# A change to a kernel

A Trainium2 kernel in Tile. Each change is traced through the code before it is run; then its result is given, and at the end why.

## The inputs

From the reference program:

~~~python
D_MODEL = 1024
BATCH = 1
SEQ = 512
DEPTH = 2
DEC_BATCH = 1
DEC_SEQ = 256
PAST_LEN = 128
GRID_W = 64
N_EVEN = (DEPTH + 1) // 2
N_ODD = DEPTH // 2
S5_WIDTH = D_MODEL // 2
S5_GROUP = 16
S5_GROUPS = S5_WIDTH // S5_GROUP
S5_STATE = 64
DT_MIN = 1e-3
DT_MAX = 1e-1
NA_HEAD_DIM = 64
NA_HEADS = (D_MODEL // 2) // NA_HEAD_DIM
NA_WIDTH = NA_HEADS * NA_HEAD_DIM
NA_ROWS_MAX = 8
NA_COLS = 16
EVEN_IN = S5_WIDTH + 3 * NA_WIDTH
EVEN_MIX = S5_WIDTH + NA_WIDTH
GQA_HEAD_DIM = 64
GQA_HEADS = D_MODEL // GQA_HEAD_DIM
GQA_KV_HEADS = GQA_HEADS // 4
GQA_GROUP = GQA_HEADS // GQA_KV_HEADS
WINDOW = 128
BLOCK = 128
ODD_IN = (GQA_HEADS + 2 * GQA_KV_HEADS) * GQA_HEAD_DIM
ODD_MIX = GQA_HEADS * GQA_HEAD_DIM
T5_BUCKETS = 32
T5_MAX_DIST = 128
D_FF = 2816
RMS_EPS = 1e-6
NEG_INF = -1e30
kernel_name = 'hybrid_s5_natten_swa_encoder'
~~~

The reference program's inputs, by name, type and shape:

~~~text
x_prompt: float32 [1, 512, 1024]
x_sample: float32 [1, 256, 1024]
norm_ffn: float32 [2, 2, 1024]
w_ffn_gate: float32 [2, 2, 1024, 2816]
w_ffn_up: float32 [2, 2, 1024, 2816]
w_ffn_down: float32 [2, 2, 2816, 1024]
norm_mix: float32 [2, 1024]
w_in_even: float32 [1, 1024, 2048]
s5_lam_re: float32 [1, 2, 32, 64]
s5_lam_im: float32 [1, 2, 32, 64]
s5_log_dt: float32 [1, 2, 32]
s5_b_re: float32 [1, 2, 32, 64, 16]
s5_b_im: float32 [1, 2, 32, 64, 16]
s5_c_re: float32 [1, 2, 32, 16, 64]
s5_c_im: float32 [1, 2, 32, 16, 64]
s5_d: float32 [1, 512]
s5_w_glu: float32 [1, 512, 512]
s5_b_glu: float32 [1, 512]
na_rpb: float32 [1, 8, 15, 31]
w_out_even: float32 [1, 1024, 1024]
w_in_odd: float32 [1, 1024, 1536]
gqa_sink: float32 [1, 16]
w_out_odd: float32 [1, 1024, 1024]
t5_table: float32 [32, 16]
norm_final: float32 [1024]
~~~

## The kernel

This version passes the check below. Parts that the changes do not touch are left out, as marked.

~~~python
# ... lines 1 to 6 stand in the diff
from concourse import mybir
from concourse.masks import make_identity
F32 = mybir.dt.float32
F32R = mybir.dt.float32r
I32 = mybir.dt.int32
AF = mybir.ActivationFunctionType
# ... lines 13 to 15 left out
P = 128
DM = 1024
KM = DM // P
NP, NS = 512, 256
NT = NP + NS
DFF = 2816
NF = DFF // P
# ... lines 23 to 27 left out
NCH = NT // CH
NCP = NP // CH
G = 32
TILES = [4, 5, 0, 1, 2, 3]
# ... lines 32 to 37 left out
class Trunk:
    def __init__(self, ctx, tc, a, y_p, y_s):
        self.tc, self.nc, self.a, self.y_p, self.y_s = tc, tc.nc, a, y_p, y_s
        nc = self.nc
        self.cp = ctx.enter_context(tc.tile_pool(name="cp", bufs=1))
        self.xp = ctx.enter_context(tc.tile_pool(name="xp", bufs=1))
        self.wp = ctx.enter_context(tc.tile_pool(name="wp", bufs=1))
        self.pp = ctx.enter_context(tc.tile_pool(name="pp", bufs=8, space=PSUM))
        self.dp = ctx.enter_context(tc.tile_pool(name="dp", bufs=1, space=DRAM))
        self.ident = self.cp.tile([P, P], F32, name="ident")
        make_identity(nc, self.ident)
        warm = self.cp.tile([P, 1], F32, name="one")
        nc.vector.memset(warm, 1.0)
        nc.scalar.activation(warm, warm, AF.Sqrt)
        self.one = warm
        self.x = [self.xp.tile([P, DM], F32, name=f"x{t}", tag=f"x{t}") for t in range(6)]
        self.queue = deque()
        self.look = 4
        self.stream = self.weights()
    def warm(self, after):
        w = self.cp.tile([P, 1], F32, tag="warm", name="warm", bufs=2)
        self.nc.scalar.activation(w, after, AF.Sqrt, bias=self.one, scale=0.0)
    def ps(self):
        return self.pp.tile([P, 512], F32, tag="ps", name="ps")
    def raw(self, src=None):
        r = self.wp.tile([P, 1024], F32, tag="raw", name="raw", bufs=7)
        if src is not None:
            self.nc.sync.dma_start(r, src)
        return r
    def big(self, shape, dt=F32, name="big"):
        return self.wp.tile(shape, dt, tag="big", name=name, bufs=9)
    def split(self, hl, lo, src):
        nc = self.nc
# ... lines 71 to 77 stand in the diff
        v = self.nc.vector
        def block(n, *at):
            r = self.raw(self.a[n][at])
# ... lines 81 to 97 stand in the diff
            v.tensor_add(s1, a21, a22)
            v.tensor_sub(a21, a11, a21)
# ... lines 100 to 130 stand in the diff
        yield from fast(0)
        for f in [0, 1, 2, 3] + [4 + e + h for h in range(4) for e in (8, 0, 4)]:
            yield from block("w_in_even", f)
        yield from out("w_out_even", 1, 0)
        for f in range(2):
            yield from block("s5_wg", f)
        for kb, half in ((1, 1), (0, 0), (0, 1)):
            yield from out("w_out_even", kb, half)
        yield from fast(1)
        yield from fast(2)
        for f in (8, 9):
            yield from block("w_in_odd", f)
        for e in range(2):
            yield from block("w_v_odd", e)
        for f in range(8):
            yield from block("w_in_odd", f)
        for kb, half in ((0, 0), (0, 1), (1, 0), (1, 1)):
            yield from out("w_out_odd", kb, half)
        yield from fast(3)
    def fetch(self, n):
        while len(self.queue) < n:
            w = next(self.stream, None)
            if w is None:
                return
            self.queue.append(w)
    def take(self, *key):
        self.fetch(1)
        k, w = self.queue.popleft()
        assert k == key, (k, key)
        self.fetch(self.look)
        return w
    def norm_half(self, t, out):
        ss = self.cp.tile([P, 4], F32, tag="ss", name="ss", bufs=6)
        self.nc.scalar.activation(out[:, 0:512], self.x[t][:, 0:512], AF.Square, accum_out=ss[:, 0:1])
        self.nc.gpsimd.tensor_scalar(ss[:, 1:2], ss[:, 0:1], 1.0 / DM, EPS, ALU.mult, ALU.add)
        return ss
    def norm_rows(self, t, gb, out, ss, parts=1):
        nc = self.nc
        nc.scalar.activation(out[:, 512:1024], self.x[t][:, 512:1024], AF.Square, accum_out=ss[:, 2:3])
        nc.scalar.activation(ss[:, 3:4], ss[:, 2:3], AF.Sqrt, bias=ss[:, 1:2], scale=1.0 / DM)
        nc.vector.reciprocal(ss[:, 0:1], ss[:, 3:4])
        for e in range(parts):
            c = slice(e * DM // parts, (e + 1) * DM // parts)
            nc.vector.scalar_tensor_tensor(out[:, c], self.x[t][:, c], ss[:, 0:1], gb[:, c], ALU.mult, ALU.mult)
    def gain(self, row):
        gb = self.raw()
        self.nc.sync.dma_start(gb, row.partition_broadcast(P))
        return gb
    def gemm(self, o, w, act, k0, n, kk=range(KM), last=KM - 1):
        for k in kk:
            for j, i in ((0, 0), (0, 1), (1, 0)):
                self.nc.tensor.matmul(o, w[k // 4][:, j, k % 4 * P : (k % 4 + 1) * P], act[i][k // 4][:, k % 4, k0 : k0 + n],
                                      start=k == 0 and (j, i) == (0, 0), stop=k == last and (j, i) == (1, 0))
    def ffn(self, q, norm, tail, extra=None):
        nc = self.nc
        v = nc.vector
        B = norm.B
        H = NT // 2
# ... lines 189 to 198 stand in the diff
                for k in range(4):
                    for j, i in ((0, 0), (0, 1), (1, 0)):
# ... lines 201 to 263 stand in the diff
            rest = norm.rest()
            for s in (norm.turn, g[0], u[0], norm.turn, g[1], u[1], g1[0], u1[0], g1[1], u1[1]):
                s()
            next(rest)
            for z in zip(g[2:], u[2:]):
                if z[0] is not g[2]:
                    next(rest, None)
                for s in z:
# ... lines 272 to 306 stand in the diff
        def step(n):
            if not st:
                if tail:
                    self.warm(act(0, 3)[:, NP - 1 : NP].bitcast(F32))
                    st["t"] = tail()
                st["w"] = [self.take(name, half, 2 * kb + e // 2, e % 2) for e in range(4)]
            t = TILES[n]
            o = self.ps()
            m = 0
            for k in range(4):
                for j, i in ((0, 0), (1, 0), (0, 1)):
                    nc.tensor.matmul(o, act(i, k)[:, t * P : (t + 1) * P], st["w"][k][:, j], start=m == 0, stop=m == 11)
                    m += 1
            xs = self.x[t][:, half * 512 : (half + 1) * 512]
            nc.vector.tensor_add(xs, o, xs)
            if tail:
                st["t"].before(t)
                st["t"].after(t)
        return [lambda n=n: step(n) for n in range(6)]
    def fgemm(self, f, hn, evac, norm=None, kk=KM):
        st = {}
        def part(n, k0, m, ks):
            if not st:
                st["w"] = [self.take(*z) for z in f]
            if ks[0] == 0:
                st["o"] = self.ps()[:, 0:m]
            self.gemm(st["o"], st["w"], hn, k0, m, ks, kk - 1)
            if ks[-1] == kk - 1:
                evac(st["o"], k0, m)
            if n == 0 and norm:
                norm.finish()
        h = kk // 2
        return [lambda: part(0, NP, NS, range(kk)), lambda: part(1, 0, NP, range(h)), lambda: part(2, 0, NP, range(h, kk))]
    def s5_matrices(self, pool, spare):
# ... lines 341 to 347 left out
        keep = [self.raw(), pool.tile([P, 480], F32, name="s5k")]
        R = [self.raw(), spare]
        class Room:
            def __init__(self, *tiles):
                self.at = [[t, 0] for t in tiles]
            def __call__(self, shape=(P, G)):
                n = math.prod(shape[1:])
                r = next(r for r in self.at if r[1] + n <= r[0].shape[1])
# ... lines 356 to 358 left out
                return z.rearrange(f"p ({names}) -> p {names}", **dict(zip("abcde", shape[1:]))) if len(shape) > 2 else z
# ... lines 360 to 391 left out
        (t, k, r, r2), sn, cs = tmp, sm(), sm()
# ... lines 393 to 440 left out
        v.tensor_scalar(ai2[:, 0], abi, -1.0, None, ALU.mult)
# ... lines 442 to 452 left out
        for h in range(2):
            s = slice(16 * h, 16 * h + 16)
            for e in range(2):
# ... lines 456 to 458 left out
                v.tensor_scalar(a8[:, 1, h, e], bi, (-1.0, 1.0)[e], None, ALU.mult)
# ... lines 460 to 475 left out
        def start(q):
            gs = slice(2 * q, 2 * q + 2)
            b, c = bc[q % 2][:, 0], bc[q % 2][:, 1]
            if q + 1 < G // 2:
                load(q + 1)
            pb_ = lambda z, r: z[:, r, gs, :].unsqueeze(3).to_broadcast(shp)
            cb_ = lambda z: z.unsqueeze(2).to_broadcast(shp)
            gp = nc.gpsimd
            n1, n2 = (w1e[:, e * 64 : (e + 1) * 64].rearrange("p (r g c) -> p r g c", r=2, g=2) for e in range(2))
            crb, cib = (z[:, gs].unsqueeze(2).to_broadcast([P, 2, 16]) for z in (cr, ci))
# ... lines 486 to 506 stand in the diff
            c = bc[q % 2][:, 1]
            pt = self.ps()
            w1f = w1.rearrange("p g r t c -> p (g r t c)")
            for e in range(4):
                nc.tensor.transpose(pt[:, e * P : (e + 1) * P], w1f[:, e * P : (e + 1) * P], self.ident)
            nc.scalar.copy(w1e, pt)
            pe, pf = self.ps(), self.ps()
# ... lines 514 to 522 left out
            nc.scalar.copy(ee[:, 0:128], pe[0:64, 0:128])
            nc.scalar.copy(ee[:, 128:240], pf[0:64, 0:112])
            v.scalar_tensor_tensor(ee[:, 112:128], eye, dsk[:, q : q + 1], ee[:, 112:128], ALU.mult, ALU.add)
# ... lines 526 to 529 left out
        load(0)
        for q in range(G // 2 + 1):
            if q:
                finish(q - 1)
                yield
# ... lines 535 to 543 stand in the diff
        yield
    def mixer0(self, norm, tail):
        nc, a = self.nc, self.a
        hn, big = norm.hn, self.big
        Ud = self.dp.tile([CH, G // 8, P, NCH], F32, name="Ud")
        Yd = self.dp.tile([CH, G // 8, P, NCH], F32, name="Yd")
        with ExitStack() as ctx:
            mp = ctx.enter_context(self.tc.tile_pool(name="mix0", bufs=1))
            uT = big([P, 4, CH, NCH], name="uT")
            for f in range(4):
                def evac(o, k0, n, f=f):
                    c0 = k0 // CH
                    nc.scalar.copy(uT[:, f, :, c0 : c0 + n // CH].rearrange("p t n -> p n t"), o.rearrange("p (n t) -> p n t", t=CH))
                weave(self.fgemm(two("w_in_even", f), hn, evac, norm if f == 0 else None))
                nc.sync.dma_start(Ud[:, f].rearrange("t p n -> p t n"), uT[:, f])
            U = big([P, G, NCH], name="U")
# ... lines 560 to 562 left out
            qT, vT = (big([P, 4, NT], name=n) for n in ("qT", "vT"))
            def qkv(h):
                z = {}
                def one(e):
                    def evac(o, k0, n):
                        if e not in z:
                            z[e] = self.raw()[:, :NT] if e else qT[:, h]
                        r = RP if k0 == 0 else RS
                        nc.scalar.activation(z[e][:, k0 : k0 + n].rearrange("p (c r) -> p r c", r=r), o.rearrange("p (r c) -> p r c", r=r),
                                             AF.Copy, scale=GQ if e == 0 else 1.0)
                    return self.fgemm(two("w_in_even", 4 + 4 * e + h), hn, evac)
                def turn():
                    vt = [vT[:, h % 2 * 2 + e].rearrange("p (b n) -> p b n", n=P) for e in range(2)]
                    for e, b in enumerate(range(0, len(NA_V), 3)):
                        pt = self.ps()[:, : 3 * P].rearrange("p (b n) -> p b n", n=P)
                        blk = NA_V[b : b + 3]
                        for c, (k0, nk) in enumerate(blk):
                            nc.tensor.transpose(pt[:nk, c], z[2][:, k0 : k0 + nk], self.ident)
                        o = vt[e // 2][:, e % 2 * 3 : e % 2 * 3 + len(blk)]
                        if all(nk == P for _, nk in blk):
                            nc.scalar.copy(o, pt)
                        else:
                            for c, (_, nk) in enumerate(blk):
                                nc.scalar.copy(o[:nk, c], pt[:nk, c])
                    qs[h] = z[0], z[1], [vt[c // 6][:, c % 6] for c in range(len(NA_V))]
                return one(2) + one(0) + one(1) + [turn]
            def na(h):
                ps, os = {}, {}
                def scores(t):
                    q, k, vt = qs[h]
                    q0, nq, k0, nk = NA_Q[t]
                    s = [self.ps() for _ in range(2)]
                    bi = self.raw()[:, 0:512].rearrange("p (e n) -> p e n", e=2)
                    nc.sync.dma_start(bi[:, :, :nk], a["na_bp"][h, t] if nk == 256 else a["na_bs"][h, t - 4])
                    p = mp.tile([P, 2, 256], F32, tag="nap", name="nap", bufs=2)
                    st = mp.tile([P, 2, 16, 2], F32, tag="nast", name="nast", bufs=4).rearrange("p a b c -> p (a b c)")[:, :6]
# ... lines 599 to 649 left out
            S = []
# ... lines 651 to 666 left out
            def scan(i):
                n = 2 if i < NCH - NCP - 1 else 1
                at = lambda z, j: z[:, :, :, j : j + (n - 1) * NCP + 1 : NCP]
                t1 = [mp.tile([P, 2, 16, 2], F32, tag="t1" if h else "nast", name="t1", bufs=1 if h else 4)[:, :, :, :n] for h in range(2)]
                t2 = [mp.tile([P, 2, 16, 2], F32, tag=f"t2{h}", name="t2", bufs=1)[:, :, :, :n] for h in range(2)]
# ... lines 672 to 678 left out
            def outputs(b):
                if b % 8 == 0:
                    mts[0] = self.raw(self.Md[:, b : b + 8].rearrange("p g n -> p (g n)"))
                w2 = self.raw(self.W2d[:, b : b + 4].rearrange("p g n -> p (g n)"))
                Sh, gb = S[b // 16], b % 16
                s2 = self.raw()[:, : 8 * NCH].rearrange("p (r g n) -> p r g n", r=2, g=4)
                nc.scalar.copy(s2[0:64], Sh[0:64, :, gb : gb + 4])
                nc.vector.tensor_copy(s2[64:P, :, :, 0:NCP], Sh[64:P, :, gb : gb + 4, NCP - 1 :: -1])
                nc.vector.tensor_copy(s2[64:P, :, :, NCP:NCH], Sh[64:P, :, gb : gb + 4, NCH - 1 : NCP - 1 : -1])
                o = self.ps()[:, 0 : 4 * NCH].rearrange("p (g n) -> p g n", g=4)
                for e in range(4):
                    nc.tensor.matmul(o[:, e], mts[0][:, (b % 8 + e) * P : (b % 8 + e + 1) * P], U[:, b + e], start=True, stop=False)
                    for r in range(2):
                        nc.tensor.matmul(o[:, e], w2[:, e * 256 + r * P : e * 256 + (r + 1) * P], s2[:, r, e], start=False, stop=r == 1)
                nc.scalar.copy(U[:, b : b + 4], o)
# ... lines 694 to 702 left out
            ob, gl = ([big([P, 4, NT], F32R, name=f"{n}{i}") for i in range(2)] for n in ("ob", "gl"))
            def part(h):
                z = qs[h][0]
                for z0, n, r in ((0, NP, RP), (NP, NS, RS)):
                    src = z[:, z0 : z0 + n].rearrange("p (c r) -> p r c", r=r)
                    hi, lo = (w[:, h, z0 : z0 + n].rearrange("p (r c) -> p r c", r=r) for w in ob)
                    self.split(hi, lo, src)
# ... lines 710 to 714 left out
            cs.insert(4, lambda: send(0))
            weave(na(3), cs, [lambda h=h: part(h) for h in range(3)])
            part(3)
            send(1)
            yT = big([P, 4, CH, NCH], name="yT")
            g = big([P, 4, NT], name="g")
            for f in range(4):
                nc.sync.dma_start(yT[:, f], Yd[:, f].rearrange("t p n -> p t n"))
                nc.scalar.activation(g[:, f].rearrange("p (n t) -> p n t", t=CH), yT[:, f].rearrange("p t n -> p n t"), AF.Gelu_apprx_tanh)
                self.split(gl[0][:, f], gl[1][:, f], g[:, f])
# ... lines 725 to 727 left out
            yl = [big([P, 4, NT], F32R, name=f"yl{i}") for i in range(2)]
            def gate(f):
                ya = {}
                def evac(o, k0, n):
                    if not ya:
                        ya[0] = self.raw()[:, :NT]
                    sg = ya[0][:, k0 : k0 + n]
                    nc.scalar.activation(sg, o, AF.Sigmoid, bias=bg[:, f : f + 1])
                    nc.vector.tensor_mul(sg, sg, g[:, f, k0 : k0 + n])
                    self.split(yl[0][:, f, k0 : k0 + n], yl[1][:, f, k0 : k0 + n], sg)
                return self.fgemm([("s5_wg", f // 2, f % 2)], [[z] for z in gl], evac, None, 4)
# ... lines 739 to 745 stand in the diff
    def mixer1(self, norm, tail):
        nc, a = self.nc, self.a
        hn = norm.hn
        with ExitStack() as ctx:
            mp = ctx.enter_context(self.tc.tile_pool(name="mix1", bufs=1))
            sk = mp.tile([P, 2, 16], F32, name="sk", tag="sk")
            nc.sync.dma_start(sk[:, 0], a["gqa_sink"])
            nc.vector.tensor_scalar(sk[:, 1], sk[:, 0], -1.0, None, ALU.mult)
            kk = self.big([P, 4, NT], F32R, name="kk")
            V = mp.tile([P, 6, 256], F32, name="V", tag="V")
            halves = slice(0, 64), slice(64, P)
            second = [mp.tile([P, 2, 4, P], F32R, tag=f"ql{i}", name="ql") for i in range(2)]
            for z in second:
                nc.gpsimd.memset(z.bitcast(F32), 0.0)
            pt6, turn = self.big([P, 6, 512], name="pt"), [0]
            qT = [self.big([P, 4, NT], name=f"qT{m}") for m in range(2)]
            def block(f, out, scale):
                def evac(o, k0, n):
                    nc.scalar.activation(out[:, k0 : k0 + n], o, AF.Copy, scale=scale)
                return self.fgemm(two("w_in_odd", f), hn, evac)
# ... lines 766 to 770 left out
            def biases(m):
                z = self.big([P, 8, 384], name="gb")
                nc.sync.dma_start(z, a["gqa_bias"][m])
                return z
            def keys(m):
                def evac(o, k0, n):
                    for e in range(2):
                        r, x = halves[e], halves[1 - e]
                        z = kk[:, 2 * m + e, k0 : k0 + n]
                        nc.scalar.copy(z[r], o[r])
                        nc.vector.tensor_sub(z[x], o[r], z[r].bitcast(F32))
                return self.fgemm(two("w_in_odd", 8 + m), hn, evac, norm if m == 0 else None)
            def att(m, store):
# ... lines 784 to 790 stand in the diff
                        nc.vector.tensor_sub(lo[r, e], q[r], hh[r, e].bitcast(F32))
                        if e:
                            nc.scalar.copy(hh[halves[0], 1], q[r])
                        else:
                            nc.gpsimd.tensor_copy(hh[halves[1], 0], hh[r, 0].bitcast(F32))
                    qq[t] = hh, lo
                def scores(u):
# ... lines 798 to 806 left out
                    st = mp.tile([P, 20], F32, tag="st", name="st", bufs=4)
                    mn, sm, es, rv, tm = (st[:, 4 * e : 4 * e + 4] for e in range(5))
                    ps = []
                    hh = (2 * m + par) * 4
                    for h2 in range(2):
                        p = self.raw()[:, : 2 * 384].rearrange("p (e n) -> p e n", e=2)
                        for e in range(2):
                            h = 2 * h2 + e
                            s = self.ps()
# ... lines 816 to 818 left out
                            nc.vector.tensor_tensor_reduce(p[:, e, :n], s[:, :n], bias[0][:, par * 4 + h, c0 : c0 + n], -1.0,
                                                           sk[:, 1, hh + h : hh + h + 1], ALU.add, ALU.min, mn[:, h : h + 1])
                            nc.scalar.activation(p[:, e, :n], p[:, e, :n], AF.Exp, bias=mn[:, h : h + 1], scale=-1.0, accum_out=sm[:, h : h + 1])
                        ps.append(p)
                    nc.vector.tensor_add(tm, mn, sk[:, 0, hh : hh + 4])
# ... lines 824 to 826 left out
                    for h in range(4):
                        z = ps[h // 2][:, h % 2, :n]
                        nc.vector.tensor_scalar(z, z, rv[:, h : h + 1], None, ALU.mult)
                    pend[u] = ps
                def values(u):
                    (t, kt, nk, c0), par = blocks[u // 2], u % 2
                    ps = pend.pop(u)
                    out = []
                    for j in range(nk):
                        pt = self.ps()
                        for h in range(4):
                            nc.tensor.transpose(pt[:, h * P : (h + 1) * P], ps[h // 2][:, h % 2, j * P : (j + 1) * P], self.ident)
                        z = pt6[:, turn[0] % 6]
                        turn[0] += 1
                        nc.scalar.copy(z, pt)
# ... lines 842 to 845 left out
                    o = self.ps()
# ... lines 847 to 862 left out
            for t in TILES:
                o = self.ps()[:, 0:256]
# ... lines 865 to 868 left out
                nc.scalar.copy(V[:, t], o)
            bias0 = biases(0)
            for f in range(4):
                weave(block(f, qT[0][:, f], GQ))
            def keep(t, o):
                nc.scalar.copy(qT[0][:, :, t * P : (t + 1) * P], o)
            weave([s for f in range(4) for s in block(4 + f, qT[1][:, f], GQ)], att(0, keep))
            ob = [[self.big([P, 4, NT], F32R, name=f"ob{m}{i}") for i in range(2)] for m in range(2)]
            for t in TILES:
                self.split(*(w[:, :, t * P : (t + 1) * P] for w in ob[0]), qT[0][:, :, t * P : (t + 1) * P])
            def store(t, o):
                self.split(*(w[:, :, t * P : (t + 1) * P] for w in ob[1]), o)
            act = [lambda i, k, m=m: ob[m][i][:, k] for m in range(2)]
            self.look = 2
            weave([s for half in range(2) for s in self.out_pass("w_out_odd", 0, half, act[0])], att(1, store))
            weave(self.out_pass("w_out_odd", 1, 0, act[1]))
            weave(self.out_pass("w_out_odd", 1, 1, act[1], tail))
    def run(self, upto=99):
        nc, a = self.nc, self.a
        rows = [("norm_ffn", 0), ("norm_mix", 0), ("norm_ffn", 1), ("norm_ffn", 2), ("norm_mix", 1), ("norm_ffn", 3)][:upto]
        def load(t):
            src = a["x_prompt"][t * P : (t + 1) * P, :] if t < 4 else a["x_sample"][(t - 4) * P : (t - 3) * P, :]
            nc.sync.dma_start(self.x[t], src)
        fast = (0, 2, 3, 5)
        def make(k):
            if k == len(rows):
                return NormOut(self, a["norm_final"][0])
            return (NormS if k in fast else NormT)(self, a[rows[k][0]][rows[k][1]])
# ... lines 897 to 902 left out
        for t in TILES:
            self.norm.before(t)
            self.norm.after(t)
        def tail(k):
            def first_use():
                self.norm = make(k)
                return self.norm
            return first_use
        stages = [lambda n, t: self.ffn(0, n, t, self.s5_matrices), self.mixer0, lambda n, t: self.ffn(1, n, t),
                  lambda n, t: self.ffn(2, n, t), self.mixer1, lambda n, t: self.ffn(3, n, t)]
        for k, s in enumerate(stages[:upto]):
            s(self.norm, tail(k + 1))
def weave(main, *sides):
    done = [0] * len(sides)
    for i, m in enumerate(main):
        m()
        for k, s in enumerate(sides):
# ... lines 920 to 925 stand in the diff
    def __init__(self, k, row):
        self.k, self.gb = k, k.gain(row)
    def before(self, t):
        self.o = self.k.raw()
        self.ss = self.k.norm_half(t, self.o)
    def after(self, t):
        k, o = self.k, self.o
        k.norm_rows(t, self.gb, o, self.ss, 2)
        dst = k.y_p[t * P : (t + 1) * P, :] if t < 4 else k.y_s[(t - 4) * P : (t - 3) * P, :]
        for e in range(2):
            c = slice(e * 512, (e + 1) * 512)
            k.nc.sync.dma_start(dst[:, c], o[:, c])
class NormT:
    late = 2
    def __init__(self, k, row):
        self.k, self.gb = k, k.gain(row)
        self.pend = []
        self.room()
    def room(self):
        self.k.look = 2
        self.hn = [[self.k.big([P, 4, NT], F32R, name=f"hn{i}{h}") for h in range(2)] for i in range(2)]
    def before(self, t):
        self.xs = self.k.raw()
        self.ss = self.k.norm_half(t, self.xs)
    def after(self, t):
        self.k.norm_rows(t, self.gb, self.xs, self.ss)
        self.pend.append((t, self.xs))
        if len(self.pend) > self.late:
            self.turn()
    def turn(self):
        k = self.k
        t, xs = self.pend.pop(0)
        pts = [k.ps() for _ in range(2)]
        for b in range(2):
            for c in range(4):
                k.nc.tensor.transpose(pts[b][:, c * P : (c + 1) * P], xs[:, (4 * b + c) * P : (4 * b + c + 1) * P], k.ident)
        self.keep(t, *(z.rearrange("p (c n) -> p c n", c=4) for z in pts))
    def keep(self, t, *pts):
        for b in range(2):
            self.k.split(*(h[b][:, :, t * P : (t + 1) * P] for h in self.hn), pts[b])
# ... lines 966 to 972 stand in the diff
        self.C = []
    def new(self, *zz):
        for z in zz:
            self.B[z] = self.k.big([P, 2, 4, NT // 2], F32R, name=f"b{z}")
    def hi(self, z, n, src):
        self.k.nc.scalar.copy(self.B[z][:, 0, :, n * P : (n + 1) * P], src)
    def lo(self, z, n, src):
        h, o = (self.B[z][:, i, :, n * P : (n + 1) * P] for i in range(2))
        self.k.nc.vector.tensor_sub(o, src, h.bitcast(F32))
    def keep(self, t, b1, b2):
        k, v = self.k, self.k.nc.vector
        copy = k.nc.scalar.copy
        n = TILES.index(t)
        if n == 0:
            self.B = {}
            self.new("11", "21")
            self.S = [k.big([P, 6, 4, P], name="S1")]
        s1 = self.S[0]
        if n < 3:
            for z, s, b in (("11", s1[:, n], b1), ("21", s1[:, 3 + n], b2)):
                self.hi(z, n, b)
                copy(s, b)
# ... lines 995 to 997 left out
        if n == 0:
            self.new("t1", "t2")
            self.S.append(k.big([P, 6, 4, P], name="S2"))
        if n % 2 == 0:
            self.c = k.raw().rearrange("p (h c n) -> p h c n", h=2, c=4)
        s2 = self.S[1]
        self.C.append(self.c[:, n % 2])
        v.tensor_sub(s1[:, n], b1, s1[:, n])
        v.tensor_sub(s2[:, n], b2, s1[:, n])
        copy(s2[:, 3 + n], b1)
        copy(self.C[n], b2)
        self.hi("t2", n, s2[:, n])
        self.hi("t1", n, s1[:, n])
    def rest(self):
        v = self.k.nc.vector
        s1, s2 = self.S
        for n in range(3):
            v.tensor_sub(s1[:, 3 + n], s1[:, 3 + n], s2[:, n])
            self.lo("t2", n, s2[:, n])
        yield
        for n in range(3):
            self.lo("t1", n, s1[:, n])
        yield
        def part(z, src):
            self.new(z)
# ... lines 1023 to 1035 stand in the diff
    half, exact = 16, 8
    n = np.abs(rel)
    nf = np.maximum(n, 1).astype(np.float32)
    large = exact + (np.log(nf / np.float32(exact)) / np.float32(math.log(128 / exact)) * np.float32(half - exact)).astype(np.int32)
    large = np.minimum(large, half - 1)
    return np.where(rel > 0, half, 0) + np.where(n < exact, n, large)
# ... lines 1042 to 1049 left out
def _layout(i):
# ... lines 1051 to 1056 left out
    for k, n in (("w_gate", "w_ffn_gate"), ("w_up", "w_ffn_up")):
        o[k] = c(i[n].reshape(4, KM, P, NF, P).transpose(0, 3, 2, 1, 4)).reshape(4, NF, P, DM)
    o["w_down"] = c(i["w_ffn_down"].reshape(4, NF, P, DM))
# ... lines 1060 to 1071 left out
    pb, pc = ([i[f"s5_{z}_{e}"][0].transpose(p) for e in ("re", "im")] for z, p in (("b", (0, 2, 1, 3)), ("c", (0, 3, 1, 2))))
# ... lines 1073 to 1080 left out
    take = lambda t: rpb[:, _na_index(t)].reshape(4, 2, P, -1).transpose(0, 2, 1, 3)
    o["na_bp"] = c(np.stack([take(t) for t in range(4)], axis=1))
    o["na_bs"] = c(np.stack([take(t) for t in range(4, 6)], axis=1))
    rel = np.arange(384)[None, :] - P - np.arange(P)[:, None]
    idx = np.where(np.abs(rel) <= 128, _t5_bucket(rel), 32)
    tab = np.concatenate([i["t5_table"], np.full((1, 16), NEG, f)], axis=0)
    o["gqa_bias"] = c(tab[idx].reshape(P, 384, 2, 8).transpose(2, 0, 3, 1))
    o["gqa_sink"] = c(np.repeat(i["gqa_sink"], P, axis=0))
    return o
def kernel(**inputs):
# ... lines 1091 to 1097 stand in the diff
    with tile.TileContext(nc) as tc, ExitStack() as ctx:
        Trunk(ctx, tc, aps, y_p, y_s).run()
    r = _run(nc, [{f"in_{k}": z for k, z in arrays.items()}], core_ids=[0])
    got = r.results[0]
    return got["y_p"].reshape(1, NP, DM), got["y_s"].reshape(1, NS, DM)
~~~

## The check

Each version is built for the chip and then run in the instruction-level simulator with its race detector on. The run must end, and the outputs must be finite and agree with the reference within bounds. A version can fail by a data race, a semaphore race, a deadlock, NaN or inf, wrong values, a read of memory that it has not written, or a refusal by the build. The simulator fills memory that was never written with NaN and refuses most reads of bytes that still belong to an earlier tile. Tile gives a tile its slot at its first write; tiles of one tag take their slots in the order in which the code first writes them, while other ready work may be reordered; a deadlock over slots is found when the kernel is built.

## Change 1, to the kernel above

~~~diff
--- before.py
+++ after.py
@@ -1,6 +1,7 @@
 import math
 from collections import deque
 from contextlib import ExitStack
+from itertools import chain
 import numpy as np
 import concourse.bass as bass
 import concourse.tile as tile
@@ -71,7 +72,7 @@
         nc.scalar.copy(hl, src)
         nc.vector.tensor_sub(lo, src, hl.bitcast(F32))
     def part(self, src):
-        w = self.wp.tile([P, 2, 512], F32R, tag="whl", name="whl", bufs=8)
+        w = self.wp.tile([P, 2, 512], F32R, tag="whl", name="whl", bufs=7)
         self.split(w[:, 0], w[:, 1], src)
         return w
     def weights(self):
@@ -81,17 +82,27 @@
             for e in range(2):
                 yield (n, *at, e), self.part(r[:, e * 512 : (e + 1) * 512])
         def down(q, b):
-            for c in (2 * b, 2 * b + 1):
-                yield from block("w_down", q, c)
-        def head(n, q, b, r1):
-            for e in range(2):
-                yield (n, q, b, f"1{e + 1}"), self.part(r1[:, e * 512 : (e + 1) * 512])
-        def quad(n, q, b, r1=None):
+            k = lambda z: ("w_down", q, b, z)
+            r1, r2 = (self.raw(self.a["w_down"][q, 2 * b + f]) for f in range(2))
+            b11, b12, b21, b22 = r1[:, :512], r1[:, 512:], r2[:, :512], r2[:, 512:]
+            yield k("11"), self.part(b11)
+            t1 = self.wp.tile([P, 512], F32, tag="st", name="st", bufs=2)
+            v.tensor_sub(t1, b12, b11)
+            v.tensor_sub(b12, b22, b12)
+            v.tensor_sub(b11, b22, t1)
+            yield k("t2"), self.part(b11)
+            yield k("t3"), self.part(b12)
+            v.tensor_sub(b12, b21, b11)
+            yield k("t4"), self.part(b12)
+            yield k("21"), self.part(b21)
+            yield k("t1"), self.part(t1)
+            yield k("22"), self.part(b22)
+        def quad(n, q, b):
             k = lambda z: (n, q, b, z)
-            headed, r1 = r1 is not None, self.raw(self.a[n][q, 2 * b]) if r1 is None else r1
+            r1 = self.raw(self.a[n][q, 2 * b])
             a11, a12 = r1[:, :512], r1[:, 512:]
-            if not headed:
-                yield k("11"), self.part(a11)
+            yield k("11"), self.part(a11)
+            yield k("12"), self.part(a12)
             r2 = self.raw(self.a[n][q, 2 * b + 1])
             a21, a22 = r2[:, :512], r2[:, 512:]
             s1 = self.wp.tile([P, 512], F32, tag="st", name="st", bufs=2)
@@ -100,31 +111,20 @@
             v.tensor_sub(a11, s1, a11)
             yield k("s2"), self.part(a11)
             yield k("s1"), self.part(s1)
-            if b < 2:
-                yield k("22"), self.part(a22)
             yield k("s3"), self.part(a21)
-            if not headed:
-                yield k("12"), self.part(a12)
             v.tensor_sub(a12, a12, a11)
             yield k("s4"), self.part(a12)
-            if b > 1:
-                yield k("22"), self.part(a22)
+            yield k("22"), self.part(a22)
         def fast(q):
             both = ("w_gate", "w_up")
-            first = lambda n, b: self.raw(self.a[n][q, b])
-            r = {n: first(n, 0) for n in both}
-            for b in range(2):
-                heads = [head(n, q, b, first(n, 2) if b else r[n]) for n in both]
-                for z in heads * 2:
-                    yield next(z)
-            for z in [quad(n, q, 0, r[n]) for n in both] * 5:
+            first, second = ([quad(n, q, b) for n in both] for b in range(2))
+            for z in first * 2 + second * 2 + first * 5:
                 yield next(z)
             for b in range(1, NF // 2):
-                for n in both:
-                    yield from quad(n, q, b, first(n, 2) if b == 1 else None)
-                    if n == "w_gate":
-                        yield from down(q, b - 1)
-            yield from down(q, NF // 2 - 1)
+                pair = second if b == 1 else [quad(n, q, b) for n in both]
+                yield from woven(chain(*pair), 10 if b == 1 else 14, down(q, b - 1), 7)
+            for c in (NF - 2, NF - 1):
+                yield from block("w_down", q, c)
         def out(n, kb, half):
             for e in range(2):
                 yield from block(n, half, 2 * kb + e)
@@ -189,10 +189,11 @@
         with ExitStack() as ctx:
             fp = ctx.enter_context(self.tc.tile_pool(name=f"ffn{q}", bufs=1))
             room = self.big([P, 2, 4, H], name="hct")
-            hl = self.big([P, 2, 2, NT], F32R, name="hl")
+            h3 = fp.tile([P, 3, 2, H], F32R, tag="h3", name="h3")
+            hs = {z: h3[:, i] for i, z in enumerate(("11", "12", "22"))}
             extra = extra(fp, room[:, 1, 2:].rearrange("p a n -> p (a n)")) if extra else iter(())
             def ct():
-                return fp.tile([P, H], F32, tag="ct", name="ct", bufs=6)
+                return fp.tile([P, H], F32, tag="ct", name="ct", bufs=5)
             def at(f, t):
                 return room[:, 0, 2 * f + t]
             def prod(o, w, z, first):
@@ -201,63 +202,97 @@
                         nc.tensor.matmul(o, w[:, j, k * P : (k + 1) * P], B[z][:, i, k], start=first and k == 0 and (j, i) == (0, 0),
                                          stop=k == 3 and (j, i) == (1, 0), skip_group_check=True)
             def quad(n, b, use):
-                bank = {}
-                def get(z):
-                    return self.take(n, q, b, z)
+                z = {}
+                def get(k):
+                    return self.take(n, q, b, k)
+                def bank():
+                    return self.ps()[:, :H]
                 def p1():
-                    bank[1] = self.ps()[:, :H]
-                    prod(bank[1], get("11"), "11", True)
-                    bank["p1"] = room[:, 1, (2 if b == 1 else 0) + (n == "w_up")]
-                    nc.scalar.copy(bank["p1"], bank[1])
+                    z["b"] = bank()
+                    prod(z["b"], get("11"), "11", True)
+                    z["p1"] = room[:, 1, (2 if b == 1 else 0) + (n == "w_up")]
+                    nc.scalar.copy(z["p1"], z["b"])
                 def p2():
-                    prod(bank[1], get("12"), "21", False)
-                def u1():
-                    use(0, 0, bank[1])
+                    o = bank()
+                    prod(o, get("12"), "21", True)
+                    v.tensor_add(z["p1"], o, z["p1"])
+                    use(0, 0, z["p1"])
                 def p6():
-                    bank[2] = self.ps()[:, :H]
-                    prod(bank[2], get("s2"), "t2", True)
-                    bank["u2"] = ct()
-                    v.tensor_add(bank["u2"], bank[2], bank["p1"])
+                    prod(z["b"], get("s2"), "t2", False)
+                    z["u2"] = ct()
+                    nc.scalar.copy(z["u2"], z["b"])
                 def p5():
-                    bank[3] = self.ps()[:, :H]
-                    prod(bank[3], get("s1"), "t1", True)
-                    bank["r5"] = ct()
-                    nc.scalar.copy(bank["r5"], bank[3])
+                    z["c"] = bank()
+                    prod(z["c"], get("s1"), "t1", True)
+                    z["r5"] = ct()
+                    nc.scalar.copy(z["r5"], z["c"])
                 def p7():
-                    prod(bank[2], get("s3"), "t3", False)
-                    u3 = bank["u3"] = ct()
-                    v.tensor_add(u3, bank[2], bank["p1"])
-                    v.tensor_add(bank["r5"], u3, bank["r5"])
-                    use(1, 1, bank["r5"])
+                    prod(z["b"], get("s3"), "t3", False)
+                    v.tensor_add(z["r5"], z["b"], z["r5"])
+                    use(1, 1, z["r5"])
                 def p3():
-                    prod(bank[3], get("s4"), "22", False)
-                    u2 = bank["u2"]
-                    v.tensor_add(u2, bank[3], u2)
-                    use(0, 1, u2)
+                    prod(z["c"], get("s4"), "22", False)
+                    v.tensor_add(z["u2"], z["c"], z["u2"])
+                    use(0, 1, z["u2"])
                 def p4():
-                    prod(bank[2], get("22"), "t4", False)
-                    p1 = bank["p1"]
-                    v.tensor_add(p1, bank[2], p1)
-                    use(1, 0, p1)
-                def p4_alone():
-                    bank[4] = self.ps()[:, :H]
-                    prod(bank[4], get("22"), "t4", True)
-                def p7_after():
-                    p7()
-                    v.tensor_add(bank["p1"], bank[4], bank["u3"])
-                    use(1, 0, bank["p1"])
-                if b < 2:
-                    return p1, p2, u1, p6, p5, p4_alone, p7_after, p3
-                return p1, p6, p5, p7, p2, u1, p3, p4
+                    prod(z["b"], get("22"), "t4", False)
+                    use(1, 0, z["b"])
+                return [p1, p2, p6, p5, p7, p3, p4]
             def gate(f, t, o):
                 nc.scalar.activation(at(f, t), o, AF.Silu)
-            def up(f, t, o):
-                v.tensor_mul(at(f, t), o, at(f, t))
-                self.split(hl[:, f, 0, t * H : (t + 1) * H], hl[:, f, 1, t * H : (t + 1) * H], at(f, t))
+            def put(z, src):
+                self.split(hs[z][:, 0], hs[z][:, 1], src)
+            def up(b):
+                last = b == NF // 2 - 1
+                sums = {}
+                def use(f, t, o):
+                    h = at(f, t)
+                    v.tensor_mul(h, o, h)
+                    if (f, t) != (0, 1):
+                        put(f"{t + 1}{f + 1}", h)
+                    if (f, t) == (0, 1):
+                        if "s1" not in hs:
+                            hb = self.big([P, 4, 2, H], F32R, name="hl")
+                            hs.update({f"s{i + 1}": hb[:, i] for i in range(4)})
+                        if last:
+                            hs["21"] = hs["s1"]
+                            put("21", h)
+                            return
+                        sums.update(s1=ct(), s2=ct())
+                        v.tensor_add(sums["s1"], h, at(1, 1))
+                        v.tensor_sub(h, at(0, 0), h)
+                        v.tensor_sub(sums["s2"], sums["s1"], at(0, 0))
+                        put("s2", sums["s2"])
+                        put("s3", h)
+                        put("s1", sums["s1"])
+                    if (f, t) == (1, 0) and not last:
+                        v.tensor_sub(h, h, sums["s2"])
+                        put("s4", h)
+                return use
+            def down(b):
+                z = {}
+                def step(h, w, bank, first, i, j):
+                    w = self.take("w_down", q, b, w)
+                    for n in range(3):
+                        if first:
+                            z[bank, n] = self.ps()
+                        o = z[bank, n]
+                        for m, (a, c) in enumerate(((0, 0), (1, 0), (0, 1))):
+                            nc.tensor.matmul(o, hs[h][:, c, n * P : (n + 1) * P], w[:, a], start=first and m == 0, stop=m == 2,
+                                             skip_group_check=True)
+                        xs = self.x[TILES[3 * i + n]][:, j * 512 : (j + 1) * 512]
+                        if (i, j) == (1, 0) or (i, j, n) == (0, 0, 0):
+                            v.scalar_tensor_tensor(xs, o, 0.5, xs, ALU.mult, ALU.add)
+                        else:
+                            y = fp.tile([P, 512], F32, tag="y", name="y", bufs=5)
+                            nc.scalar.activation(y, o, AF.Copy, scale=0.5)
+                            nc.gpsimd.dma_start(xs, y, accum_op=ALU.add)
+                return [lambda s=s: step(*s) for s in (
+                    ("11", "11", "b", True, 0, 0), ("s2", "t2", "b", False, 0, 1), ("s3", "t3", "b", False, 1, 1),
+                    ("22", "t4", "b", False, 1, 0), ("12", "21", "a", True, 0, 0), ("s1", "t1", "c", True, 1, 1),
+                    ("s4", "22", "c", False, 0, 1))]
             def pair(b):
-                return quad("w_gate", b, gate), quad("w_up", b, up)
-            hs = [[hl[:, f, i] for i in range(2)] for f in range(2)]
-            pos = {t: n for n, t in enumerate((4, 5, 0, 1, 2, 3))}
+                return quad("w_gate", b, gate), quad("w_up", b, up(b))
             g, u = pair(0)
             g1, u1 = pair(1)
             self.look = 4
@@ -272,35 +307,35 @@
                     s()
             for b in range(1, NF // 2):
                 g, u = (z[2:] for z in (g1, u1)) if b == 1 else pair(b)
-                middle = self.rows(hs, q, b - 1, pos)
-                if b == NF // 2 - 1:
-                    middle.insert(0, lambda: self.warm(at(1, 0)[:, 0:1]))
-                for s in (*g, *middle, *u):
+                for s in woven(iter(g + u), len(g + u), iter(down(b - 1)), 7):
                     s()
                     if b > 1:
                         next(extra, None)
-            for s in self.rows(hs, q, NF // 2 - 1, pos, tail):
+            for _ in extra:
+                pass
+            self.warm(at(1, 0)[:, 0:1])
+            act = lambda f, i, n: hs[f"{n // 3 + 1}{f + 1}"][:, i, n % 3 * P : (n % 3 + 1) * P]
+            for s in self.rows(act, q, tail):
                 s()
-    def rows(self, hs, q, b, pos, tail=None):
+    def rows(self, act, q, tail):
         nc = self.nc
         st = {}
-        def step(t):
+        def step(n):
+            t = TILES[n]
             if not st:
-                st["t"] = tail and tail()
-                st["w"] = [[self.take("w_down", q, c, e) for e in range(2)] for c in (2 * b, 2 * b + 1)]
+                st["t"] = tail()
+                st["w"] = [[self.take("w_down", q, c, e) for e in range(2)] for c in (NF - 2, NF - 1)]
             for half in range(2):
                 o = self.ps()
-                for n, (h, w) in enumerate(zip(hs, st["w"])):
+                for f, w in enumerate(st["w"]):
                     for j, i in ((0, 0), (1, 0), (0, 1)):
-                        nc.tensor.matmul(o, h[i][:, pos[t] * P : (pos[t] + 1) * P], w[half][:, j],
-                                         start=n == 0 and (j, i) == (0, 0), stop=n == len(hs) - 1 and (j, i) == (0, 1))
+                        nc.tensor.matmul(o, act(f, i, n), w[half][:, j], start=f == 0 and (j, i) == (0, 0), stop=f == 1 and (j, i) == (0, 1))
                 xs = self.x[t][:, half * 512 : (half + 1) * 512]
                 nc.vector.scalar_tensor_tensor(xs, o, 0.5, xs, ALU.mult, ALU.add)
-                if tail and half == 0:
+                if half == 0:
                     st["t"].before(t)
-            if tail:
-                st["t"].after(t)
-        return [lambda t=t: step(t) for t in TILES]
+            st["t"].after(t)
+        return [lambda n=n: step(n) for n in range(6)]
     def out_pass(self, name, kb, half, act, tail=None):
         nc = self.nc
         st = {}
@@ -486,21 +521,29 @@
             for r in range(2):
                 gp.tensor_mul(n1[:, r], b[:, r], crb)
                 gp.tensor_mul(n2[:, r], b[:, 1 - r], cib)
+            yield
             gp.tensor_sub(bb[:, 0, :2], n1[:, 0], n2[:, 0])
             gp.tensor_add(bb[:, 1, :2], n1[:, 1], n2[:, 1])
             gp.tensor_scalar(cn, c[:, 1], -1.0, None, ALU.mult)
+            yield
             gp.tensor_mul(m1, cb_(c[:, 0]), pb_(P2, 0))
             gp.tensor_mul(m2, cb_(cn), pb_(P2, 1))
+            yield
             gp.tensor_add(w2[:, :, 0], m1, m2)
             gp.tensor_mul(m1, cb_(cn), pb_(P2, 0))
+            yield
             gp.tensor_mul(m2, cb_(c[:, 0]), pb_(P2, 1))
             gp.tensor_sub(w2[:, :, 1], m1, m2)
+            yield
             gp.tensor_mul(m1, cb_(bb[:, 0, :2]), pb_(P1, 0))
             gp.tensor_mul(m2, cb_(bb[:, 1, :2]), pb_(P1, 1))
+            yield
             gp.tensor_sub(w1[:, :, 0], m1, m2)
             gp.tensor_mul(m1, cb_(bb[:, 0, :2]), pb_(P1, 1))
+            yield
             gp.tensor_mul(m2, cb_(bb[:, 1, :2]), pb_(P1, 0))
             gp.tensor_add(w1[:, :, 1], m1, m2)
+            yield
         def finish(q):
             gs = slice(2 * q, 2 * q + 2)
             nc.gpsimd.dma_start(self.W2d[:, gs, :], w2.rearrange("p g r t c -> p g (r t c)"))
@@ -535,9 +578,7 @@
                 yield
                 store(q - 1)
             if q < G // 2:
-                start(q)
-                for _ in range(8):
-                    yield
+                yield from start(q)
         for t_ in range(CH):
             nc.sync.dma_start(self.Md[t_ * 16 : (t_ + 1) * 16],
                               self.Ed[:, 0:16, (7 - t_) * 16 : (7 - t_) * 16 + P].rearrange("g c n -> c g n"))
@@ -739,7 +780,6 @@
             self.look = 3
             for f in range(4):
                 weave(gate(f))
-            self.look = 4
             weave(self.out_pass("w_out_even", 1, 1, lambda i, k: ob[i][:, k]))
             weave(self.out_pass("w_out_even", 0, 0, lambda i, k: yl[i][:, k]))
             weave(self.out_pass("w_out_even", 0, 1, lambda i, k: yl[i][:, k], tail))
@@ -784,7 +824,7 @@
                 bias, pend, pts, qq = [] if m else [bias0], {}, [], {}
                 def queries(t):
                     q = qT[m][:, :, t * P : (t + 1) * P]
-                    hh = self.wp.tile([P, 2, 512], F32R, tag="whl", name="whl", bufs=8).rearrange("p e (h n) -> p e h n", h=4)
+                    hh = self.wp.tile([P, 2, 512], F32R, tag="whl", name="whl", bufs=7).rearrange("p e (h n) -> p e h n", h=4)
                     lo = second[len(qq) % 2]
                     for e, r in enumerate(halves):
                         nc.scalar.copy(hh[r, e], q[r])
@@ -920,6 +960,13 @@
             while done[k] < round((i + 1) * len(s) / len(main)):
                 s[done[k]]()
                 done[k] += 1
+def woven(main, n, side, m):
+    done = 0
+    for i in range(n):
+        yield next(main)
+        while done < round((i + 1) * m / n):
+            yield next(side)
+            done += 1
 def two(n, f):
     return [(n, f, e) for e in range(2)]
 class NormOut:
@@ -966,7 +1013,7 @@
     def finish(self):
         while self.pend:
             self.turn()
-        self.k.look = 4
+        self.k.look = 3
 class NormS(NormT):
     def room(self):
         self.k.look = 2
@@ -1023,13 +1070,13 @@
             for n in range(3):
                 self.hi(z, n, src(n))
                 self.lo(z, n, src(n))
-        part("t4", lambda n: s1[:, 3 + n])
-        yield
         for n in range(3):
             v.tensor_sub(s2[:, 3 + n], self.C[n], s2[:, 3 + n])
         part("t3", lambda n: s2[:, 3 + n])
         yield
         part("22", lambda n: self.C[n])
+        yield
+        part("t4", lambda n: s1[:, 3 + n])
         yield
 GQ = 0.125
 def _t5_bucket(rel):
@@ -1091,7 +1138,7 @@
     import concourse.bacc as _bacc
     from concourse.bass_utils import run_bass_kernel_spmd as _run
     arrays = _layout({k: np.asarray(v) for k, v in inputs.items()})
-    nc = _bacc.Bacc("TRN2", target_bir_lowering=False, num_devices=1, dynamic_dma_scratch_size=8192)
+    nc = _bacc.Bacc("TRN2", target_bir_lowering=False, num_devices=1, dynamic_dma_scratch_size=2048)
     aps = {k: nc.dram_tensor(f"in_{k}", z.shape, mybir.dt.from_np(z.dtype), kind="ExternalInput").ap() for k, z in arrays.items()}
     y_p = nc.dram_tensor("y_p", (NP, DM), F32, kind="ExternalOutput").ap()
     y_s = nc.dram_tensor("y_s", (NS, DM), F32, kind="ExternalOutput").ap()
~~~

### Trace

1. Hunks in order.
 - `chain` is imported.
 - `whl` goes from 8 to 7 slots in `part` and `queries`.
 - The `down`, `quad`, `fast` streams are rewritten (`raw`, `st`, `whl`).
 - In `ffn`, the early `hl` tile goes. `h3` [P,3,2,384] is added in pool `ffn{q}`, `ct` drops from 6 to 5, and a `big` tile `hb` is made inside `up`.
 - `quad` becomes seven products over two banks.
 - A seven-product `down` adds into `x` by DVE or by an accumulating DMA through tag `y` (5 slots).
 - `rows` now serves only the last block.
 - `start(q)` becomes a generator.
 - `look` is 3 after `finish`, and one `look = 4` goes.
 - `woven` is added.
 - `rest()` now makes `t3`, `22`, `t4` instead of `t4`, `t3`, `22`.
 - The DMA scratch goes from 8192 to 2048.

2. Do stream keys match the takes? The stream for q=0 gives gate/up `11`, `12` of b=0, the same of b=1, then five alternating pairs `s2,s1,s3,s4,22`. The consumer runs `g[0],u[0],g[1],u[1],g1[0],u1[0],g1[1],u1[1]`, then `zip(g[2:], u[2:])` with p6,p5,p7,p3,p4 taking `s2,s1,s3,s4,22`. For b=1 both sides use 10 and 7, for b=2..10 both use 14 and 7, with the same `woven` rounding. `down` yields `11,t2,t3,t4,21,t1,22`, and the steps take the same list. The end gives `("w_down", q, 20|21, e)`, as `rows` takes. The assert in `take` holds.

3. Do the weight tiles fit 7 slots? `rows` calls `tail()` before its takes, and `room()` sets `look = 2`. It holds four weights and at most two are queued after the fourth take, so six are live. `NormOut` leaves `look` alone, but it comes after ffn 3, whose weights end the stream.

4. Is the gate/up algebra right? The `z["b"]` bank holds P1 and is copied to `p1`. It then gains P6 (copied as `u2`), P7 (added to `r5` for use(1,1)) and P4 (used for (1,0)). `c` holds P5, copied, then P3, so `u2` + P5 + P3 gives (0,1). These are Winograd's sums. The DVE adds take one PSUM input each, and no GpSimd operand lies in PSUM.

5. Are the activation parts written before `down` reads them? For b=0 the calls come in order (0,0), (1,1), (0,1), (1,0). `put` fills `11`, `22`, then `s2,s3,s1`, then `12` and `s4`. `at(1,1)` and `at(0,0)` are written before the sums read them. All parts exist before the first `down(0)` step. For b=10, `hs["21"] = hs["s1"]` is set at (0,1), at the end of the up quad. With 14 and 7, down step 6 (`s1`) has run after main step 12 (round(12·7/14)=6), and up p3 is main step 13, so the last `s1` read precedes the overwrite in code order and tracked dependencies order the two.

6. The accumulating DMA: `nc.gpsimd.dma_start(xs, y, accum_op=ALU.add)` has SBUF ends and float32 on both sides. The Trainium skill's page on DMA allows accumulation on SWDGE only, which this is, and asks that an earlier access to the same bytes be waited for by semaphore. `xs` and `y` are ordinary tiles and no critical section surrounds them, so Tile tracks each access and emits those waits. Whether 2048 bytes of scratch suffice is not decided by a printed line.

7. `big` slots, bufs=9. First writes in ffn 0, whose norm is `NormS` (0 is in `fast`):
 - `keep`, tiles 0..2, writes `b11`, `b21`, `S1`: 3 tiles.
 - `keep`, tiles 3..5, writes `S2`, `bt2`, `bt1`: 6 tiles.
 - `g[0]` copies to `room[:, 1, 0]`: 7 tiles.

 The loose end is `hb`, which formerly was `hl` with its own place in the order. When is it first written?

8. `rest()` against the zip loop. The first `next(rest)` writes lo of `t2`, and p6 runs with no further `next`. Then:
 - next gives lo of `t1`, then g p5, u p5.
 - next gives `part("t3", ...)`, the 8th slot, then both p7.
 - next gives `part("22", ...)`, the 9th slot, then g p3, u p3.
 - next gives `part("t4", ...)`, then both p4.

 In u p3, `use(0, 1, z["u2"])` meets `"s1" not in hs`, makes `hb = self.big([P, 4, 2, H], ...)`, and `put("s2", sums["s2"])` writes it. So `hb` is the 10th first write and `t4` the 11th.

9. Which slot does each get? `S2` is last read by `part("t3", lambda n: s2[:, 3 + n])`, so it is released after `t3`, and `hb` takes that slot. The live tiles are then `b11`, `b21`, `bt1`, `bt2`, `bt3`, `b22`, `room`, `hb` and `S1`: nine. `bt4` needs a slot. Is `S1` free? `part("t4", lambda n: s1[:, 3 + n])` reads it as the very source of `bt4`, so `S1` cannot be released until `bt4` has been written.

10. Can another tile be released first? All `b*` tiles are operands of the quads for b=2..10 (`prod(o, w, z, first)` reads `B[z]`). `room` holds `p1` and `at(1, 0)` for the pending p4, and the later quads write and read it. `hb` is read by `down(0)` (`s2`, `s3`, `s1`, `s4`), in the b=1 loop. Its `s4` is written only after p4, which needs `bt4`. Every release therefore lies behind `bt4`.

11. Could reordering save it? Tiles of one tag are first written in code order, so `hb` stays before `bt4`. If `hb` waited, `bt4` would wait too. The old order wrote `hl` 8th and `t4` 9th, freeing `S1` for `t3` and then `S2` for `22`. Swapping `t4` to the end while `hb` comes before it removes that. The cycle is `bt4` write → slot → release of `S1` → `bt4` write.

12. Space, in bytes per partition: x 24576, raw 28672, big 110592, whl 28672, st 4096, h3 9216, ct 7680, y 10240, s5k 1920, constants about 800. This sums to about 226464, against 229376 − 2048 = 227328. Parts of `s5_matrices` are in left-out lines, so the total cannot be closed. A refusal for space stays possible but unproven.

13. Others: `start(q)` has eight yields, replacing the eight before, and all its GpSimd work precedes `finish(q)`. `for _ in extra: pass` drains it before the pool closes. `act` in `rows` reads `11`, `12`, `21`, `22`, all put for b=10.

14. Weighing: the slot cycle follows from printed lines and holds on every schedule in the first FFN. The build should find a deadlock over tag `big`. The unseen space total is the only rival, with less behind it.

Verdict before the run: it deadlocks (chance of passing: 6 in 100).

### Result

The version deadlocked.

~~~text
DeadlockException: Deadlock detected!
Tile bt4_614 (needed by I-615, InstTensorCopy from kernel.py::1025) is waiting for a slot of tag 'big' of pool 'wp' (bufs=9); all of that tag's slots are held by S1_143, b11_141, b21_142, b22_551, bt1_216, bt2_217, bt3_508, hct_229, hl_602.
Tile whl_913 (needed by I-914, InstTensorCopy from kernel.py::72) is waiting for a slot of tag 'whl' (without tag= or offset=, a tile's tag is its name) of pool 'wp' (bufs=7); all of that tag's slots are held by whl_515, whl_532, whl_720, whl_803, whl_834, whl_870, whl_892.
Tile st_1303 (needed by I-1304, InstTensorTensor from kernel.py::109) is waiting for a slot of tag 'st' (without tag= or offset=, a tile's tag is its name) of pool 'wp' (bufs=2); all of that tag's slots are held by st_1018, st_992.
Tile raw_1043 (needed by I-1334, InstTensorCopy from kernel.py::499) is waiting for a slot of tag 'raw' (without tag= or offset=, a tile's tag is its name) of pool 'wp' (bufs=7); all of that tag's slots are held by raw_1045, raw_1240, raw_1301, raw_911, raw_965, raw_967, raw_990.
If the tiles on a line above must be live at the same time, raise bufs= for their tag or give some of them another tag.
  line 1145, in kernel: with tile.TileContext(nc) as tc, ExitStack() as ctx:
~~~

## Trying a fix

Steps 8 to 11 found it: bt4_614 lacks a `big` slot (bufs=9) because hl_602 precedes it and S1_143 is its source. `t4` must precede `hb`. Mended too: block 1's early `use(0, 0, ...)` clobbers block 0; `put("s4", ...)` precedes the previous `s4` step.

~~~diff
--- before.py
+++ after.py
@@ -217,6 +217,9 @@
                     prod(o, get("12"), "21", True)
                     v.tensor_add(z["p1"], o, z["p1"])
-                    use(0, 0, z["p1"])
+                    if b != 1:
+                        use(0, 0, z["p1"])
                 def p6():
+                    if b == 1:
+                        use(0, 0, z["p1"])
                     prod(z["b"], get("s2"), "t2", False)
                     z["u2"] = ct()
@@ -965,5 +968,5 @@
     for i in range(n):
         yield next(main)
-        while done < round((i + 1) * m / n):
+        while done < math.ceil((i + 1) * m / n):
             yield next(side)
             done += 1
@@ -1076,5 +1079,4 @@
         yield
         part("22", lambda n: self.C[n])
-        yield
         part("t4", lambda n: s1[:, 3 + n])
         yield
~~~

`bt4` takes the slot of `S2`, then `hb` that of `S1`: nine live. Block 1 keeps its first sum in `room[:, 1, 2:]` until p6. Rounding 13·7/14 gave 6, so down's seventh step read the next block's `s4`; `ceil` gives 7 before the last up product, and 7 for 9·7/10. Stream and consumer share `woven`, so keys still match. The 2048-byte DMA scratch and the seven `whl` slots remain risks. Chance of passing: 77 in 100.

The patched version passed the check.

The run confirms that the build now ends and the check passes; the patched version was not run on a chip. The patch cures the slot cycle. It gives up the turn between parts `22` and `t4`, and block 1's `use(0, 0, ...)` in p2. By the code, making `t4` right after `t3`, in the same turn and before `22`, would also break the cycle; that was not run. The `p2`/`p6` and `ceil` edits rest on the code, since no run tested any hunk alone.

## Why change 1 failed

The rule is in the check's text: a slot is taken at first write, in code order within a tag. A copy into a full tag therefore needs a slot that comes free before its own source does. Before the change, `hl` and `t4` were both written before `t3` and `22`, so `S1` and `S2` came free in turn.

A second rule concerns parts shared by two blocks: tracked dependencies keep the order of the code, so a write placed before an older block's last read gives that read the new value. Before the change, `u1` was a step of its own behind the prologue, and `for s in (*g, *middle, *u):` ran the rows of the earlier block before any product of `u`.

On a chip. The build stops while the instructions are being ordered, so no program exists and nothing reaches a chip.

The trace in hindsight. Steps 8 to 10 decided it. Step 12's sum of 226464 against 227328 recounts; it rested partly on left-out lines, and the patched version, with the same tiles, passed, so space was no obstacle.

Step 5 is incomplete. In the prologue, `u1[1]` runs `use(0, 0, z["p1"])` for b=1, and `g1[1]` writes `at(0, 0)` before b=0's sums read it. The step also tested only `s1`: with 14 and 7 the seventh down step, which reads `s4`, follows main step 14, where `put("s4", h)` has already stored the next block; with 10 and 7 it follows main step 10 likewise. The deadlock stopped the build before either could show as wrong values. Step 14 is therefore wrong that space was the only rival.

Step 1 miscounts the banks: `p1`, `p2` and `p5` each call `bank()`, so a quad uses three. Step 10 is wrong that the pending p4 needs `p1`: `p4` uses `z["b"]`, and `room` stays live because `at(1, 0)` and the later quads still use it.

To carry over. When a change moves the first write of a tile in a fully used tag, list that tag's first writes in code order and check that no tile takes the slot a copy needs before its source can be released. Where two blocks are interleaved over shared parts, also check that each part's last read precedes the next block's write.
